# A change to a kernel

A Trainium2 kernel in Tile for eight cores. Each change is traced through the code before it is run; then its result is given, and at the end why.

## The inputs

From the reference program:

~~~python
D_MODEL = 1024
BATCH = 1
SEQ = 512
DEPTH = 2
CHUNK = 64
D_MIX = D_MODEL
GLA_DV = 96
GLA_DK = 48
GLA_WIDTH = 3 * D_MODEL // 8
GLA_HEADS = GLA_WIDTH // GLA_DV
GLA_KEY_WIDTH = GLA_HEADS * GLA_DK
GLA_GATE_RANK = 16
GLA_GATE_TAU = 16.0
CONV_WIDTH = D_MODEL // 4
CONV_KERNEL = 31
ATT_HEAD_DIM = 64
ATT_WIDTH = 3 * D_MODEL // 8
ATT_HEADS = ATT_WIDTH // ATT_HEAD_DIM
ATT_LEFT_CHUNKS = 8
ATT_BAND_CHUNKS = ATT_LEFT_CHUNKS + 1
ATT_BAND = ATT_BAND_CHUNKS * CHUNK
MAX_REL_DIST = 128
N_REL = 2 * MAX_REL_DIST + 1
D_FF = 4 * D_MODEL
EPS = 1e-6
NEG_INF = -1e30
IN_SIZES = (
    GLA_KEY_WIDTH,
    GLA_KEY_WIDTH,
    GLA_WIDTH,
    GLA_WIDTH,
    GLA_GATE_RANK,
    2 * CONV_WIDTH,
    ATT_WIDTH,
    ATT_WIDTH,
    ATT_WIDTH,
)
D_IN = int(sum(IN_SIZES))
IN_SPLITS = [int(s) for s in np.cumsum(IN_SIZES)[:-1]]
kernel_name = "hybrid_gla_conformer_chunkattn_encoder"
_first_inputs = setup_float32
_narrow_inputs = setup_float32
~~~

The reference program's inputs, by name, type and shape, before any split over the cores:

~~~text
x: bfloat16 [1, 512, 1024]
norm_mix: bfloat16 [2, 1024]
w_in: bfloat16 [2, 1024, 2832]
w_gla_gate: bfloat16 [2, 16, 192]
b_gla_gate: bfloat16 [2, 192]
gla_norm: bfloat16 [2, 384]
w_dw: bfloat16 [2, 31, 256]
b_dw: bfloat16 [2, 256]
conv_ln_g: bfloat16 [2, 256]
conv_ln_b: bfloat16 [2, 256]
rel_bias: bfloat16 [2, 6, 257]
w_out: bfloat16 [2, 1024, 1024]
norm_ffn: bfloat16 [2, 1024]
w_up: bfloat16 [2, 1024, 4096]
w_down: bfloat16 [2, 4096, 1024]
norm_final: bfloat16 [1024]
~~~

## The kernel

This version passes the check below. Lines that stand in the diff are not repeated here, as marked.

~~~python
import concourse.bass as bass
from concourse import mybir
BF = mybir.dt.bfloat16
F32 = mybir.dt.float32
ALU = mybir.AluOpType
ACT = mybir.ActivationFunctionType
AX = mybir.AxisListType
EPS = 1e-6
GROUPS = [list(range(8))]
SECT = {"k": (2064, 384), "lu": (1152, 528), "v": (2448, 384), "q": (1680, 384),
        "gqk": (0, 384), "gv": (384, 384), "gg": (768, 384)}
def input_shard_spec():
    ax = ("core_a", "core_b", "hbm")
    return {
        "x": (None, ax, None),
        "w_up": (None, None, ax),
        "w_down": (None, ax, None),
    }
def kernel(tc, ins, outs):
    nc = tc.nc
    V, S, G, T = nc.vector, nc.scalar, nc.gpsimd, nc.tensor
    SYNC = mybir.DependencyInfo(mybir.DependencyClass.Sync, mybir.DependencyReason.DATA)
    erev_d = nc.dram_tensor("erev_scratch", [12, 576], BF)
    def after(dma, inst):
        if inst is not None:
            tc.add_manual_dep(dma.ins, inst.ins.name, SYNC, reason="pace")
    with tc.sbuf_pool(name="const", bufs=1) as cp, \
            tc.sbuf_pool(name="wts", bufs=1) as wp, \
            tc.sbuf_pool(name="work", bufs=1) as sp, \
            tc.psum_pool(name="psa", bufs=4) as pa, \
            tc.psum_pool(name="psb", bufs=3) as pb, \
            tc.psum_pool(name="psw", bufs=1) as pw:
        def A(shape, dt=F32):
            return pa.tile(shape, dt, name="pA", tag="pA")
        def B(shape, dt=F32):
# ... lines 36 to 44 stand in the diff
            d = nc.sync.dma_start(t[:], ins["w_in"][l, :, c0:c0 + n].rearrange("(k p) n -> p k n", p=128))
# ... lines 46 to 53 stand in the diff
            d2 = nc.sync.dma_start(wo[:, 4:9, :], ins["w_out"][l, 384:1024, :].rearrange("(c p) d -> p c d", p=128))
            after(d1, dep)
            after(d2, dep)
            W[l]["out"] = wo
        def load_up(l, dep=None):
            wu = wp.tile([128, 8, 512], BF, name=f"wu{l}")
            after(nc.sync.dma_start(wu[:], ins["w_up"][l].rearrange("(k p) f -> p k f", p=128)), dep)
            W[l]["up"] = wu
        def load_down(l, dep=None):
# ... lines 63 to 85 stand in the diff
                        pattern=[[-1, 128]], channel_multiplier=1)
        wrm = cp.tile([128, 512], BF, name="wrm")
        V.memset(wrm[:], 0.5)
        pwt = pw.tile([128, 512], F32, name="pwt")
        def warm(n):
            for _ in range(n):
                T.matmul(pwt[:], lhsT=ident[:], rhs=wrm[:], start=True, stop=True)
        ones_b = cp.tile([128, 128], BF, name="ones_b")
        V.memset(ones_b[:], 1.0)
        oneslr = cp.tile([128, 128], F32, name="ones256")
        V.memset(oneslr[:], 1.0 / 256)
        o16 = cp.tile([64, 1], F32, name="o16")
        V.memset(o16[:], 1.0 / 16)
# ... lines 99 to 119 stand in the diff
                        pattern=[[0, 1]], channel_multiplier=-1)
        G.affine_select(out=hm[:, 1:2], in_=hm[:, 1:2], compare_op=ALU.is_ge, fill=0.0, base=-48,
                        pattern=[[0, 1]], channel_multiplier=1)
        hms = cp.tile([96, 2], F32, name="hms")
        V.tensor_scalar(hms[:], hm[:], 48.0 ** -0.5, None, op0=ALU.mult)
        lr17 = cp.tile([17, 64], BF, name="lr17")
# ... lines 126 to 133 stand in the diff
        G.memset(tj[:], 1.0)
        G.affine_select(out=tj[:], in_=tj[:], compare_op=ALU.is_gt, fill=0.0, base=0,
                        pattern=[[0, 8], [-1, 8], [1, 8]], channel_multiplier=0)
        G.affine_select(out=tj[:], in_=tj[:], compare_op=ALU.is_ge, fill=0.0, base=0,
                        pattern=[[1, 8], [0, 8], [-1, 8]], channel_multiplier=0)
        tl = cp.tile([96, 8, 8], F32, name="tl")
        G.memset(tl[:], 0.0)
        G.affine_select(out=tl[:], in_=tl[:], compare_op=ALU.is_ge, fill=-1e30, base=0,
                        pattern=[[1, 8], [-1, 8]], channel_multiplier=0)
        mj = cp.tile([96, 8, 8], F32, name="mj")
        G.tensor_copy(mj[:].rearrange("p a b -> p (a b)"),
                      tj[:].rearrange("p c a b -> p (c a b)")[:, bass.ds(pid * 64, 64)])
        ml = cp.tile([96, 8], F32, name="ml")
        G.tensor_copy(ml[:], tl[:].rearrange("p c a -> p (c a)")[:, bass.ds(pid * 8, 8)])
        j2 = cp.tile([128, 128], BF, name="j2")
        G.memset(j2[:], 0.0)
        for base in (-63, -191):
            G.affine_select(out=j2[:], in_=j2[:], compare_op=ALU.not_equal, fill=1.0, base=base,
                            pattern=[[1, 128]], channel_multiplier=1)
# ... lines 153 to 167 stand in the diff
            T.transpose(p1[:], st1[:], ident[0:60, 0:60])
# ... lines 169 to 178 stand in the diff
            V.memset(erev[:], 0.0)
# ... lines 180 to 206 stand in the diff
                inc = cc.remote_dma_broadcast_einops(dst, src, remote_sem=s, repeat="R p f -> S p R f")
                cc.wait_inc(s, inc, acquire=[dst])
            def a2a(dst, src):
                s = sems.pop(0)
                inc = cc.remote_dma_broadcast_einops(dst, src, remote_sem=s, rearrange="R p S f -> S p R f")
                cc.wait_inc(s, inc, acquire=[dst])
            def bc(ap, shape):
                return ap.to_broadcast(shape)
            def rsq(out, in_, which):
                S.activation(out, in_, ACT.Ln, bias=epsc[0:out.shape[0], which:which + 1])
                S.activation(out, out, ACT.Exp, scale=-0.5)
            def sigmoid(out, x, eng):
                xc = out
                eng.tensor_scalar(xc, x, -44.0, None, op0=ALU.max)
                S.activation(xc, xc, ACT.Exp, scale=-1.0)
                S.activation(xc, xc, ACT.Ln, bias=1.0)
                S.activation(xc, xc, ACT.Exp, scale=-1.0)
            def square(h):
                sq = sp.tile([128, 8, 64], BF, name="sq")
                S.activation(sq[:], h[:], ACT.Square)
                return sq
            def sumsq_bc(sq):
                p = B([128, 64])
                for k in range(8):
                    T.matmul(p[:], lhsT=ones_b[:], rhs=sq[:, k, :], start=(k == 0), stop=(k == 7))
# ... lines 232 to 240 stand in the diff
                def projN(out, s, c0, n):
                    for k in range(8):
                        T.matmul(out, lhsT=hg[:, k, :], rhs=w[s][:, k, c0:c0 + n], start=(k == 0), stop=(k == 7))
                pk = B([128, 3, 64])
                for i in range(3):
                    projT(pk[:, i, :], "k", 128 * i, 128)
# ... lines 247 to 258 stand in the diff
                sk = sp.tile([128, 3, 64], BF, name="sk")
                e_sk = V.tensor_tensor(sk[:], pk[:], Rb(128, 3), op=ALU.mult)
# ... lines 261 to 266 stand in the diff
                pu = B([128, 4, 64])
                for i in range(4):
                    projT(pu[:, i, :], "lu", 16 + 128 * i, 128)
                pz = A([64, 192])
                T.matmul(pz[:], lhsT=lr17[:], rhs=wg[l][:], start=True, stop=True)
                az = sp.tile([64, 192], F32, name="az")
                S.activation(az[:], pz[:], ACT.Abs)
                S.activation(az[:], az[:], ACT.Exp, scale=-1.0)
                S.activation(az[:], az[:], ACT.Ln, bias=1.0)
                ut = sp.tile([128, 4, 64], F32, name="ut")
# ... lines 277 to 304 stand in the diff
                for d in range(2):
                    s_ = slice(64 * d, 64 * d + 64)
                    V.scalar_tensor_tensor(qbd[s_, :, s_], pq[s_, :, :], 0.125, bc(R[s_, 0:64].unsqueeze(1), [64, 3, 64]),
                                           op0=ALU.mult, op1=ALU.mult)
                pS = []
                for i in range(3):
                    pS.append(A([128, 512]))
                    T.matmul(pS[i][:], lhsT=j2[:], rhs=bias[l][:, i, :], start=True, stop=False)
                pgk = B([64, 192])
                projN(pgk[:], "gqk", 192, 192)
                kd = sp.tile([64, 192], BF, name="kd")
                V.scalar_tensor_tensor(kd[:], pgk[:], rn[0:64], ed[:], op0=ALU.mult, op1=ALU.mult)
# ... lines 317 to 323 stand in the diff
                for i in range(2):
                    T.matmul(pkv[:, i, :], lhsT=kd[:, 96 * i:96 * i + 96], rhs=gv[:, 192 * i:192 * i + 192],
                             start=True, stop=True)
                t0 = sp.tile([96, 2, 96], F32, name="t0")
                V.tensor_scalar(t0[:], pkv[:, :, 0:96], hm[:, 0:1], None, op0=ALU.mult)
                sg = sp.tile([96, 2, 96], BF, name="sg")
                e_sg = V.scalar_tensor_tensor(sg[:], pkv[:, :, 96:192], hm[:, 1:2], t0[:], op0=ALU.mult, op1=ALU.add)
# ... lines 331 to 336 stand in the diff
                def softmax(i):
                    V.tensor_reduce(nm[i][:], pS[i][:], axis=AX.X, op=ALU.max, negate=True)
                    e = S.activation(pr[i][:], pS[i][:], ACT.Exp, bias=nm[i][:, 0:1], accum_out=rsum[i][:, 0:1])
                    V.reciprocal(rsum[i][:], rsum[i][:])
                    dr = sp.tile([128, 128], BF, name="dr", bufs=3)
                    V.tensor_scalar(dr[:], ident[:], rsum[i][:, 0:1], None, op0=ALU.mult)
                    return dr
                dr = [softmax(0)]
                pgq = B([96, 2, 64])
                for i in range(2):
                    projT(pgq[:, i, :], "gqk", 96 * i, 96)
                qm = sp.tile([96, 2, 2, 64], BF, name="qm")
                for hh in range(2):
                    V.scalar_tensor_tensor(qm[:, :, hh, :], pgq[:], hms[:, hh:hh + 1], Rb(96, 2),
                                           op0=ALU.mult, op1=ALU.mult)
                dr.append(softmax(1))
                pg = B([96, 4, 64])
                for i in range(4):
                    projT(pg[:, i, :], "gg", 96 * i, 96)
# ... lines 356 to 368 stand in the diff
                for i in range(2):
# ... lines 370 to 385 stand in the diff
                def pv_stage(i):
                    pT = A([128, 4, 128])
                    for t in range(4):
                        T.matmul(pT[:, t, :], lhsT=pr[i][:, 128 * t:128 * t + 128], rhs=dr[i][:], start=True, stop=True)
                    PT = sp.tile([128, 4, 128], BF, name="PT", bufs=2)
                    S.copy(PT[:], pT[:])
                    return PT
# ... lines 393 to 399 stand in the diff
                PT0 = pv_stage(0)
                PT1 = pv_stage(1)
                pc = B([128, 2, 64])
                for t in range(2):
                    for k in range(31):
                        T.matmul(pc[:, t, :], lhsT=dg[:, 2 * k + t, :], rhs=hb[:, t, k:k + 64],
                                 start=(k == 0), stop=(k == 30))
                hf = sp.tile([128, 2, 64], F32, name="hf")
                for t in range(2):
                    V.tensor_scalar(hf[:, t, :], pc[:, t, :], prm[:, 40 + 2 * l + t:41 + 2 * l + t], None, op0=ALU.add)
                o_stage(0, PT0)
                pmu = B([128, 64])
                for t in range(2):
                    T.matmul(pmu[:], lhsT=oneslr[:], rhs=hf[:, t, :], start=(t == 0), stop=(t == 1))
                V.tensor_tensor(hf[:], hf[:], bc(pmu[:].unsqueeze(1), [128, 2, 64]), op=ALU.subtract)
                sc = sp.tile([128, 2, 64], F32, name="sc")
                S.activation(sc[:], hf[:], ACT.Square)
                PT2 = pv_stage(2)
                o_stage(1, PT1)
                po = B([96, 4, 64])
                for h in range(4):
                    i, hh = divmod(h, 2)
                    for j in range(8):
                        T.matmul(po[:, h, :], lhsT=rg[:, j, 96 * i:96 * i + 96], rhs=qw[:, i, j, hh, :],
                                 start=(j == 0), stop=(j == 7))
                so = sp.tile([96, 4, 64], BF, name="so")
                S.activation(so[:], po[:], ACT.Square)
                pva = B([128, 64])
                for t in range(2):
                    T.matmul(pva[:], lhsT=oneslr[:], rhs=sc[:, t, :], start=(t == 0), stop=(t == 1))
                rc = sp.tile([128, 64], F32, name="rc")
                rsq(rc[:], pva[:], 2)
                gs = sp.tile([96, 4, 64], F32, name="gs")
                G.tensor_tensor(gs[:], gt[:], eg[:], op=ALU.mult)
                G.tensor_tensor(gs[:], gs[:], bc(prm[0:96, 52 + 4 * l:56 + 4 * l].unsqueeze(2), [96, 4, 64]), op=ALU.mult)
                pso = B([96, 4, 64])
                T.matmul(pso[:], lhsT=ones_b[0:96, 0:96], rhs=so[:], start=True, stop=True)
                ro = sp.tile([96, 4, 64], F32, name="ro")
                rsq(ro[:], pso[:], 1)
                V.tensor_tensor(hf[:], hf[:], bc(rc[:].unsqueeze(1), [128, 2, 64]), op=ALU.mult)
                for t in range(2):
                    V.tensor_scalar(hf[:, t, :], hf[:, t, :], prm[:, 44 + 2 * l + t:45 + 2 * l + t],
                                    prm[:, 48 + 2 * l + t:49 + 2 * l + t], op0=ALU.mult, op1=ALU.add)
                ec = sp.tile([128, 2, 64], F32, name="ec")
                sigmoid(ec[:], hf[:], V)
                V.tensor_tensor(mix_c[:], hf[:], ec[:], op=ALU.mult)
# ... lines 446 to 483 stand in the diff
                    for f in range(4):
# ... lines 485 to 546 stand in the diff
~~~

## The check

Each version is built for the chip and then run in the instruction-level simulator with its race detector on. The run must end, and the outputs must be finite and agree with the reference within bounds. A version can fail by a data race, a semaphore race, a deadlock, NaN or inf, wrong values, a read of memory that it has not written, or a refusal by the build. The simulator fills memory that was never written with NaN and refuses most reads of bytes that still belong to an earlier tile. Tile gives a tile its slot at its first write; tiles of one tag take their slots in the order in which the code first writes them, while other ready work may be reordered; a deadlock over slots is found when the kernel is built.

## Change 1, to the kernel above

~~~diff
--- before.py
+++ after.py
@@ -36,9 +36,9 @@
             return pb.tile(shape, dt, name="pB", tag="pB")
         S.preload_act_table_set("natural_log_exp_and_others")
         xin = sp.tile([64, 1024], BF, name="xin", tag="snd", bufs=2)
-        nc.scalar.dma_start(xin[:], ins["x"][0])
+        nc.sync.dma_start(xin[:], ins["x"][0])
         st0 = cp.tile([16, 128], BF, name="st0")
-        nc.scalar.dma_start(st0[:], ins["norm_mix"][:, :].rearrange("l (k p) -> (l k) p", p=128))
+        nc.sync.dma_start(st0[:], ins["norm_mix"][:, :].rearrange("l (k p) -> (l k) p", p=128))
         def load_sect(l, s, dep=None):
             c0, n = SECT[s]
             t = wp.tile([128, 8, n], BF, name="w_" + s)
@@ -46,8 +46,26 @@
             after(d, dep)
             return t
         W = [dict(), dict()]
-        for s in ("k", "lu", "v"):
-            W[0][s] = load_sect(0, s)
+        W[0]["k"] = load_sect(0, "k")
+        st2 = cp.tile([124, 128], BF, name="st2")
+        nc.sync.dma_start(st2[:], ins["w_dw"][:, :, :].rearrange("l k (t p) -> (l k t) p", p=128))
+        rel = sp.tile([12, 257], BF, name="rel", tag="rl", bufs=2)
+        nc.sync.dma_start(rel[:], ins["rel_bias"][:, :, :].rearrange("l h r -> (l h) r"))
+        W[0]["lu"] = load_sect(0, "lu")
+        wg = []
+        for l in range(2):
+            t = cp.tile([17, 192], BF, name=f"wg{l}")
+            nc.sync.dma_start(t[0:16, :], ins["w_gla_gate"][l])
+            nc.sync.dma_start(t[16:17, :], ins["b_gla_gate"][l:l + 1, :])
+            wg.append(t)
+        W[0]["v"] = load_sect(0, "v")
+        st1 = cp.tile([60, 128], BF, name="st1")
+        V.memset(st1[:], 0.0)
+        nc.sync.dma_start(st1[16:32, :], ins["norm_ffn"][:, :].rearrange("l (k p) -> (l k) p", p=128))
+        nc.sync.dma_start(st1[32:40, :], ins["norm_final"][:].rearrange("(k p) -> k p", p=128))
+        for row, nm in ((40, "b_dw"), (44, "conv_ln_g"), (48, "conv_ln_b")):
+            nc.sync.dma_start(st1[row:row + 4, :], ins[nm][:, :].rearrange("l (k p) -> (l k) p", p=128))
+        nc.sync.dma_start(st1[52:60, 0:96], ins["gla_norm"][:, :].rearrange("l (k p) -> (l k) p", p=96))
         def load_wo(l, dep=None):
             wo = wp.tile([128, 9, 1024], BF, name="wo")
             d1 = nc.sync.dma_start(wo[0:96, 0:4, :], ins["w_out"][l, 0:384, :].rearrange("(c p) d -> p c d", p=96))
@@ -63,23 +81,6 @@
             wd = wp.tile([128, 4, 1024], BF, name=f"wd{l}")
             after(nc.sync.dma_start(wd[:], ins["w_down"][l].rearrange("(f p) d -> p f d", p=128)), dep)
             W[l]["down"] = wd
-        st1 = cp.tile([60, 128], BF, name="st1")
-        V.memset(st1[:], 0.0)
-        nc.scalar.dma_start(st1[16:32, :], ins["norm_ffn"][:, :].rearrange("l (k p) -> (l k) p", p=128))
-        nc.scalar.dma_start(st1[32:40, :], ins["norm_final"][:].rearrange("(k p) -> k p", p=128))
-        for row, nm in ((40, "b_dw"), (44, "conv_ln_g"), (48, "conv_ln_b")):
-            nc.scalar.dma_start(st1[row:row + 4, :], ins[nm][:, :].rearrange("l (k p) -> (l k) p", p=128))
-        nc.scalar.dma_start(st1[52:60, 0:96], ins["gla_norm"][:, :].rearrange("l (k p) -> (l k) p", p=96))
-        st2 = cp.tile([124, 128], BF, name="st2")
-        nc.scalar.dma_start(st2[:], ins["w_dw"][:, :, :].rearrange("l k (t p) -> (l k t) p", p=128))
-        rel = sp.tile([12, 257], BF, name="rel", tag="rl", bufs=2)
-        nc.scalar.dma_start(rel[:], ins["rel_bias"][:, :, :].rearrange("l h r -> (l h) r"))
-        wg = []
-        for l in range(2):
-            t = cp.tile([17, 192], BF, name=f"wg{l}")
-            nc.scalar.dma_start(t[0:16, :], ins["w_gla_gate"][l])
-            nc.scalar.dma_start(t[16:17, :], ins["b_gla_gate"][l:l + 1, :])
-            wg.append(t)
         ident = cp.tile([128, 128], BF, name="ident")
         G.memset(ident[:], 0.0)
         G.affine_select(out=ident[:], in_=ident[:], compare_op=ALU.not_equal, fill=1.0, base=0,
@@ -99,21 +100,11 @@
         epsc = cp.tile([128, 3], F32, name="epsc")
         for i_, e_ in enumerate((1024 * EPS, 96 * EPS, EPS)):
             V.memset(epsc[:, i_:i_ + 1], e_)
-        negone = cp.tile([128, 1], F32, name="negone")
-        V.memset(negone[:], -1.0)
         umat = cp.tile([64, 64], F32, name="umat")
         G.memset(umat[:], 1.0 / 16)
         G.affine_select(out=umat[:], in_=umat[:], compare_op=ALU.is_gt, fill=0.0, base=0,
                         pattern=[[-1, 64]], channel_multiplier=1)
         pid = G.partition_id()
-        tp = cp.tile([128, 8], F32, name="tp")
-        G.memset(tp[:], 1.0)
-        for r in range(8):
-            sgn, base = (-1, 63) if r % 2 == 0 else (1, -64)
-            G.affine_select(out=tp[:, r:r + 1], in_=tp[:, r:r + 1], compare_op=ALU.is_ge, fill=0.0,
-                            base=base, pattern=[[0, 1]], channel_multiplier=sgn)
-        par = cp.tile([128, 1], F32, name="par")
-        G.tensor_copy(par[:], tp[:, bass.ds(pid, 1)])
         hm = cp.tile([96, 2], F32, name="hm")
         G.memset(hm[:], 1.0)
         G.affine_select(out=hm[:, 0:1], in_=hm[:, 0:1], compare_op=ALU.is_ge, fill=0.0, base=47,
@@ -126,8 +117,8 @@
         G.memset(lr17[:], 1.0)
         qbd = cp.tile([128, 3, 128], BF, name="qbd")
         G.memset(qbd[:], 0.0)
-        sm2 = cp.tile([128, 448], BF, name="sm2")
-        G.memset(sm2[:, 384:388], 0.0)
+        sm2 = cp.tile([128, 64], BF, name="sm2")
+        G.memset(sm2[:, 0:4], 0.0)
         halo_all = cp.tile([128, 9, 60], BF, name="halo_all")
         G.memset(halo_all[:, 0, :], 0.0)
         tj = sp.tile([96, 8, 8, 8], F32, name="tj", tag="snd", bufs=2)
@@ -153,15 +144,15 @@
         warm(8)
         gmx = cp.tile([128, 16], F32, name="gmx")
         p0 = B([128, 16], BF)
-        T.transpose(p0[:], st0[:], ident[0:16, 0:16])
-        V.tensor_scalar(gmx[:], p0[:], 32.0, None, op0=ALU.mult)
         hT = sp.tile([128, 8, 64], F32, name="hT", bufs=2)
         px = B([128, 8, 64], BF)
         for k in range(8):
             T.transpose(px[:, k, :], xin[:, 128 * k:128 * k + 128], ident[0:64, 0:64])
         V.tensor_copy(hT[:], px[:])
+        T.transpose(p0[:], st0[:], ident[0:16, 0:16])
+        V.tensor_scalar(gmx[:], p0[:], 32.0, None, op0=ALU.mult)
         prm = cp.tile([128, 60], F32, name="prm")
-        wdw = cp.tile([128, 124], F32, name="wdw")
+        wdw = cp.tile([128, 124], BF, name="wdw")
         bias = [cp.tile([128, 3, 512], BF, name=f"bias{l}") for l in range(2)]
         def setup_params():
             p1 = B([128, 60], BF)
@@ -169,10 +160,11 @@
             V.tensor_copy(prm[:], p1[:])
             V.tensor_scalar(prm[:, 16:40], prm[:, 16:40], 32.0, None, op0=ALU.mult)
             V.tensor_scalar(prm[:, 52:60], prm[:, 52:60], 96.0 ** 0.5, None, op0=ALU.mult)
+        def setup_wdw():
             p2 = B([128, 124], BF)
             T.transpose(p2[:], st2[:], ident[0:124, 0:124])
             V.tensor_copy(wdw[:], p2[:])
-        def setup_bias():
+        def setup_erev():
             erev = sp.tile([12, 576], BF, name="erev", tag="ffh0")
             relc = cp.tile([12, 1], F32, name="relc")
             V.tensor_copy(relc[:], rel[:, 256:257])
@@ -180,27 +172,34 @@
             V.tensor_scalar(erev[:, 0:384], erev[:, 0:384], relc[:, 0:1], None, op0=ALU.add)
             V.tensor_copy(erev[:, 384:575], rel[:, 255:64:-1])
             nc.scalar.dma_start(erev_d[:, :], erev[:])
-            for l in range(2):
-                gext = sp.tile([128, 3, 960], BF, name="gext", tag="qwg")
-                G.memset(gext[:, :, 512:960], -1e30)
-                for hh in range(2):
-                    src = bass.AP(erev_d, (l * 6 + hh) * 576, [[1, 64], [1152, 3], [1, 512]])
-                    nc.scalar.dma_start(gext[64 * hh:64 * hh + 64, :, 0:512], src)
-                G.tensor_copy(bias[l][:], gext[:, :, bass.ds(448 - pid * 64, 512)])
-        def build_diag(l):
+        def setup_bias(l, dep=None):
+            gext = sp.tile([128, 3, 960], BF, name="gext", tag="qwg")
+            G.memset(gext[:, :, 512:960], -1e30)
+            for hh in range(2):
+                src = bass.AP(erev_d, (l * 6 + hh) * 576, [[1, 64], [1152, 3], [1, 512]])
+                after(nc.scalar.dma_start(gext[64 * hh:64 * hh + 64, :, 0:512], src), dep)
+            G.tensor_copy(bias[l][:], gext[:, :, bass.ds(448 - pid * 64, 512)])
+        def build_diag(l, dep=None):
             dg = wp.tile([128, 62, 128], BF, name="diag")
-            for c in range(62):
-                V.tensor_scalar(dg[:, c, :], ident[:], wdw[:, l * 62 + c:l * 62 + c + 1], None, op0=ALU.mult)
+            for c in range(0, 62, 8):
+                n = min(8, 62 - c)
+                e = V.tensor_tensor(dg[:, c:c + n, :], ident[:].unsqueeze(1).to_broadcast([128, n, 128]),
+                                    wdw[:, l * 62 + c:l * 62 + c + n].unsqueeze(2).to_broadcast([128, n, 128]),
+                                    op=ALU.mult)
+                after(e, dep)
             return dg
-        setup_bias()
         rk = cp.tile([128, 8, 192], BF, name="rk")
-        rv = cp.tile([128, 8, 448], BF, name="rv")
+        rv = cp.tile([64, 8, 384], BF, name="rv")
+        rvo = cp.tile([128, 4, 384], BF, name="rvo")
+        rh = cp.tile([128, 8, 64], BF, name="rh")
         rg = cp.tile([96, 8, 192], BF, name="rg")
-        rx = [cp.tile([128, 8, 2, 64], BF, name=f"rx{h}") for h in range(4)]
+        rxx = [cp.tile([128, 2048], BF, name=f"rx{h}") for h in range(2)]
+        rx = [rxx[q // 2][:, 1024 * (q % 2):1024 * (q % 2) + 1024].rearrange("p (r a b) -> p r a b", r=8, a=2)
+              for q in range(4)]
+        fin = [t[:].rearrange("p (r f) -> p r f", r=8) for t in rxx]
         rs = [cp.tile([128, 8, 128], BF, name=f"rs{q}") for q in range(4)]
-        fin_all = cp.tile([128, 8, 512], BF, name="fin_all")
-        shared = [t[:] for t in [rk, rv, rg] + rx + rs + [fin_all]]
-        with tc.collective(replica_groups=GROUPS, shared_outs=shared, sems=23) as cc:
+        shared = [t[:] for t in [rk, rv, rh, rg] + rxx + rs]
+        with tc.collective(replica_groups=GROUPS, shared_outs=shared, sems=27) as cc:
             sems = list(cc.sems)
             def ag(dst, src):
                 s = sems.pop(0)
@@ -232,9 +231,10 @@
                 return p
             for l in range(2):
                 w = W[l]
-                hg = sp.tile([128, 8, 64], BF, name="hg")
-                V.tensor_tensor(hg[:], hT[:], bc(gmx[:, 8 * l:8 * l + 8].unsqueeze(2), [128, 8, 64]), op=ALU.mult)
-                sq = square(hT)
+                if l == 0:
+                    hg = sp.tile([128, 8, 64], BF, name="hg")
+                    V.tensor_tensor(hg[:], hT[:], bc(gmx[:, 0:8].unsqueeze(2), [128, 8, 64]), op=ALU.mult)
+                    sq = square(hT)
                 def projT(out, s, c0, m):
                     for k in range(8):
                         T.matmul(out, lhsT=w[s][:, k, c0:c0 + m], rhs=hg[:, k, :], start=(k == 0), stop=(k == 7))
@@ -247,12 +247,11 @@
                 pss = A([128, 2, 64])
                 for k in range(8):
                     T.matmul(pss[:, 0, :], lhsT=ones_b[:], rhs=sq[:, k, :], start=(k == 0), stop=(k == 7))
-                for d in range(2):
-                    for k in range(8):
-                        T.matmul(pss[64 * d:64 * d + 64, 1, 0:1], lhsT=sq[:, k, :], rhs=ones_b[:, 0:1],
-                                 start=(k == 0), stop=(k == 7))
+                for k in range(8):
+                    T.matmul(pss[0:64, 1, 0:1], lhsT=sq[:, k, :], rhs=ones_b[:, 0:1], start=(k == 0), stop=(k == 7))
                 R = sp.tile([128, 65], F32, name="R")
-                rsq(R[:], pss[:].rearrange("p a b -> p (a b)")[:, 0:65], 0)
+                rsq(R[:, 0:64], pss[:, 0, :], 0)
+                rsq(R[0:64, 64:65], pss[0:64, 1, 0:1], 0)
                 rn = R[:, 64:65]
                 def Rb(p, n):
                     return bc(R[0:p, 0:64].unsqueeze(1), [p, n, 64])
@@ -261,6 +260,11 @@
                 ag(rk[:], sk[:].rearrange("p a b -> p (a b)"))
                 if l == 0:
                     w["q"] = load_sect(0, "q", e_sk)
+                    setup_erev()
+                    setup_bias(0)
+                    setup_wdw()
+                    dg = build_diag(0)
+                    setup_params()
                 plr = B([16, 64])
                 projT(plr[:], "lu", 0, 16)
                 V.tensor_tensor(lr17[0:16, :], plr[:], R[0:16, 0:64], op=ALU.mult)
@@ -277,28 +281,34 @@
                 V.tensor_tensor(ut[:], pu[:], Rb(128, 4), op=ALU.mult)
                 eb = sp.tile([128, 2, 64], F32, name="eb")
                 sigmoid(eb[:], ut[:, 2:4, :], V)
-                pv = B([128, 384])
-                for d in range(2):
-                    projN(pv[64 * d:64 * d + 64, :], "v", 0, 384)
+                pv = B([64, 384])
+                projN(pv[:], "v", 0, 384)
+                sv = sp.tile([64, 384], BF, name="sv")
+                e_sv = S.activation(sv[:], pv[:], ACT.Identity, scale=rn[0:64])
+                ag(rv[:], sv[:])
+                G.tensor_copy(rvo[64:128, :, :], rv[:].rearrange("p (t u) f -> p t u f", u=2)[:, :, 1, :])
                 la = sp.tile([64, 192], F32, name="la")
                 V.scalar_tensor_tensor(la[:], pz[:], 0.0, az[:], op0=ALU.min, op1=ALU.subtract)
                 hb = sp.tile([128, 2, 94], BF, name="hb")
                 V.tensor_tensor(hb[:, :, 30:94], ut[:, 0:2, :], eb[:], op=ALU.mult)
-                G.tensor_copy(sm2[:, 388:448].rearrange("p (a b) -> p a b", a=2), hb[:, :, 64:94])
+                G.tensor_copy(sm2[:, 4:64].rearrange("p (a b) -> p a b", a=2), hb[:, :, 64:94])
                 pd = A([96, 512])
                 for i in range(2):
                     T.matmul(pd[:, 256 + i:257 + i], lhsT=la[:, 96 * i:96 * i + 96], rhs=o16[:], start=True, stop=True)
                 T.matmul(pd[0:64, 0:192], lhsT=umat[:], rhs=la[:], start=True, stop=True)
-                V.tensor_copy(sm2[0:96, 384:386], pd[:, 256:258])
-                V.tensor_tensor(sm2[0:96, 386:388], pd[:, 256:258], sm2[0:96, 384:386], op=ALU.subtract)
+                V.tensor_copy(sm2[0:96, 0:2], pd[:, 256:258])
+                V.tensor_tensor(sm2[0:96, 2:4], pd[:, 256:258], sm2[0:96, 0:2], op=ALU.subtract)
                 ed = sp.tile([64, 192], F32, name="ed")
                 S.activation(ed[:], pd[0:64, 0:192], ACT.Exp)
-                e_sv = V.tensor_scalar(sm2[:, 0:384], pv[:], rn, par[:, 0:1], op0=ALU.mult, op1=ALU.mult)
-                ag(rv[:], sm2[:])
+                ag(rh[:], sm2[:])
                 if l == 0:
                     w["gqk"] = load_sect(0, "gqk", e_sv)
                     w["gv"] = load_sect(0, "gv", e_sv)
                     w["gg"] = load_sect(0, "gg", e_sv)
+                else:
+                    w["gv"] = load_sect(1, "gv", e_sk)
+                    w["gg"] = load_sect(1, "gg", e_sv)
+                    load_wo(1, e_sv)
                 pq = B([128, 3, 64])
                 for i in range(3):
                     projT(pq[:, i, :], "q", 128 * i, 128)
@@ -317,7 +327,7 @@
                 pgv = B([64, 384])
                 projN(pgv[:], "gv", 0, 384)
                 gv = sp.tile([64, 384], BF, name="gv")
-                V.tensor_scalar(gv[:], pgv[:], rn[0:64], None, op0=ALU.mult)
+                S.activation(gv[:], pgv[:], ACT.Identity, scale=rn[0:64])
                 for i in range(3):
                     T.matmul(pS[i][:], lhsT=qbd[:, i, :], rhs=rk[:, :, 64 * i:64 * i + 64], start=False, stop=True)
                 pkv = B([96, 2, 192])
@@ -331,6 +341,10 @@
                 ag(rg[:], sg[:].rearrange("p a b -> p (a b)"))
                 if l == 0:
                     load_wo(0, e_sg)
+                    load_up(0, e_sg)
+                else:
+                    load_up(1, e_sg)
+                    load_down(1, e_sg)
                 nm = [sp.tile([128, 1], F32, name=f"nm{i}") for i in range(3)]
                 pr = [sp.tile([128, 512], BF, name=f"pr{i}") for i in range(3)]
                 rsum = [sp.tile([128, 1], F32, name=f"rsum{i}") for i in range(3)]
@@ -356,13 +370,10 @@
                 gt = sp.tile([96, 4, 64], F32, name="gt")
                 V.tensor_tensor(gt[:], pg[:], Rb(96, 4), op=ALU.mult)
                 eg = sp.tile([96, 4, 64], F32, name="eg")
-                sigmoid(eg[:], gt[:], V)
+                sigmoid(eg[:], gt[:], G)
                 dr.append(softmax(2))
-                if l == 0:
-                    setup_params()
-                    dg = build_diag(0)
                 en = sp.tile([96, 2, 8], F32, name="en")
-                V.tensor_tensor(en[:].rearrange("p a r -> p r a"), rv[0:96, :, 384:386], rv[0:96, :, 386:388],
+                V.tensor_tensor(en[:].rearrange("p a r -> p r a"), rh[0:96, :, 0:2], rh[0:96, :, 2:4],
                                 op=ALU.add)
                 wl = sp.tile([96, 2, 8], F32, name="wl")
                 wt = sp.tile([96, 2, 8, 8], F32, name="wt")
@@ -370,16 +381,17 @@
                     V.tensor_tensor(wt[:, i], mj[:], bc(en[:, i:i + 1, :], [96, 8, 8]), op=ALU.mult)
                 V.tensor_reduce(wl[:], wt[:], axis=AX.X, op=ALU.add)
                 V.tensor_tensor(wl[:], wl[:], bc(ml[:].unsqueeze(1), [96, 2, 8]), op=ALU.add)
-                S.activation(wl[:], wl[:], ACT.Exp)
-                G.tensor_copy(halo_all[:, 1:9, :], rv[:, :, 388:448])
+                wb = sp.tile([96, 2, 8], BF, name="wb")
+                S.activation(wb[:], wl[:], ACT.Exp)
+                G.tensor_copy(halo_all[:, 1:9, :], rh[:, :, 4:64])
                 G.tensor_copy(hb[:, :, 0:30],
                               halo_all[:].rearrange("p r f -> p (r f)")[:, bass.ds(pid * 60, 60)]
                               .rearrange("p (a b) -> p a b", a=2))
                 qw = sp.tile([96, 2, 8, 2, 64], BF, name="qw", tag="qwg")
                 for i in range(2):
-                    for j in range(8):
-                        eng = G if j % 2 else V
-                        eng.tensor_scalar(qw[:, i, j, :, :], qm[:, i, :, :], wl[:, i, j:j + 1], None, op0=ALU.mult)
+                    V.tensor_tensor(qw[:, i].rearrange("p j a b -> p j (a b)"),
+                                    bc(qm[:, i].rearrange("p a b -> p (a b)").unsqueeze(1), [96, 8, 128]),
+                                    bc(wb[:, i, :].unsqueeze(2), [96, 8, 128]), op=ALU.mult)
                 mix_g = sp.tile([96, 4, 64], BF, name="mix_g")
                 mix_c = sp.tile([128, 2, 64], BF, name="mix_c")
                 mix_a = sp.tile([128, 3, 64], BF, name="mix_a")
@@ -393,7 +405,8 @@
                 def o_stage(i, PT):
                     pO = A([128, 128])
                     for r in range(8):
-                        T.matmul(pO[:], lhsT=rv[:, r, 128 * i:128 * i + 128], rhs=PT[:, r // 2, :],
+                        src, p0_ = (rv[:, r], 0) if r % 2 == 0 else (rvo[64:128, r // 2], 64)
+                        T.matmul(pO[:], lhsT=src[:, 128 * i:128 * i + 128], rhs=PT[p0_:p0_ + 64, r // 2, :],
                                  start=(r == 0), stop=(r == 7))
                     V.tensor_copy(mix_a[0:64, i, :], pO[0:64, 0:64])
                     return V.tensor_copy(mix_a[64:128, i, :], pO[64:128, 64:128])
@@ -446,38 +459,36 @@
                 V.tensor_tensor(ro[:], ro[:], gs[:], op=ALU.mult)
                 V.tensor_tensor(mix_g[:], po[:], ro[:], op=ALU.mult)
                 e_ma = o_stage(2, PT2)
-                if l == 0:
-                    load_up(0, e_ma)
                 wo = w["out"]
-                py = A([128, 8, 64])
+                py = [A([128, 2, 64]) for _ in range(4)]
                 h2 = sp.tile([128, 8, 64], F32, name="hT", bufs=2)
                 xs = sp.tile([128, 8, 64], BF, name="xs")
+                for m in range(8):
+                    ms = slice(128 * m, 128 * m + 128)
+                    for c in range(2):
+                        T.matmul(py[m // 2][:, m % 2, :], lhsT=wo[:, 4 + c, ms], rhs=mix_c[:, c, :],
+                                 start=(c == 0), stop=False)
+                    for c in range(3):
+                        T.matmul(py[m // 2][:, m % 2, :], lhsT=wo[:, 6 + c, ms], rhs=mix_a[:, c, :],
+                                 start=False, stop=False)
                 for q in range(4):
                     for m in (2 * q, 2 * q + 1):
                         ms = slice(128 * m, 128 * m + 128)
                         for c in range(4):
-                            T.matmul(py[:, m, :], lhsT=wo[0:96, c, ms], rhs=mix_g[:, c, :], start=(c == 0), stop=False)
-                        for c in range(2):
-                            T.matmul(py[:, m, :], lhsT=wo[:, 4 + c, ms], rhs=mix_c[:, c, :], start=False, stop=False)
-                        for c in range(3):
-                            T.matmul(py[:, m, :], lhsT=wo[:, 6 + c, ms], rhs=mix_a[:, c, :], start=False, stop=(c == 2))
+                            T.matmul(py[q][:, m % 2, :], lhsT=wo[0:96, c, ms], rhs=mix_g[:, c, :],
+                                     start=False, stop=(c == 3))
                     ks = slice(2 * q, 2 * q + 2)
-                    V.tensor_tensor(h2[:, ks, :], hT[:, ks, :], py[:, ks, :], op=ALU.add)
+                    V.tensor_tensor(h2[:, ks, :], hT[:, ks, :], py[q][:], op=ALU.add)
                     e_xs = V.tensor_tensor(xs[:, ks, :], h2[:, ks, :],
                                            bc(prm[:, 16 + 8 * l + 2 * q:18 + 8 * l + 2 * q].unsqueeze(2), [128, 2, 64]),
                                            op=ALU.mult)
-                    ag(rx[q][:].rearrange("p r a b -> p r (a b)"), xs[:, ks, :].rearrange("p a b -> p (a b)"))
+                    ag(rx[q].rearrange("p r a b -> p r (a b)"), xs[:, ks, :].rearrange("p a b -> p (a b)"))
                 hT = h2
                 if l == 0:
                     load_down(0, e_xs)
-                    for s in ("k", "lu", "v", "q"):
-                        W[1][s] = load_sect(1, s, e_xs)
+                    W[1]["k"] = load_sect(1, "k", e_xs)
                 sq2 = square(hT)
-                pss2 = sumsq_bc(sq2)
-                r2 = sp.tile([128, 64], F32, name="r2")
-                V.tensor_scalar(r2[:], pss2[:], 1024 * EPS, None, op0=ALU.add)
-                V.reciprocal(r2[:], r2[:])
-                warm(10)
+                warm(6)
                 wu, wd = w["up"], w["down"]
                 pf = [A([128, 512]) for _ in range(4)]
                 for q in range(4):
@@ -485,62 +496,85 @@
                         for k in range(2):
                             T.matmul(pf[f][:], lhsT=wu[:, 2 * q + k, 128 * f:128 * f + 128],
                                      rhs=rx[q][:, :, k, :], start=(q == 0 and k == 0), stop=(q == 3 and k == 1))
+                pss2 = sumsq_bc(sq2)
+                r2 = sp.tile([128, 64], F32, name="r2")
+                V.tensor_scalar(r2[:], pss2[:], 1024 * EPS, None, op0=ALU.add)
+                V.reciprocal(r2[:], r2[:])
+                if l == 0:
+                    dg = build_diag(1, e_xs)
                 hh_ = []
                 for f in range(4):
                     rl = sp.tile([128, 512], BF, name="rl", bufs=2)
-                    S.activation(rl[:], pf[f][:], ACT.Relu)
+                    e_rl = S.activation(rl[:], pf[f][:], ACT.Relu)
                     h4 = sp.tile([128, 512], BF, name=f"ffh{f}")
-                    e_h4 = V.tensor_tensor(h4[:], rl[:], rl[:], op=ALU.mult)
+                    V.tensor_tensor(h4[:], rl[:], rl[:], op=ALU.mult)
                     hh_.append(h4)
-                if l == 0:
-                    for s in ("gqk", "gv", "gg"):
-                        W[1][s] = load_sect(1, s, e_h4)
-                    dg = build_diag(1)
+                    if l == 0 and f == 0:
+                        W[1]["lu"] = load_sect(1, "lu", e_rl)
+                        W[1]["v"] = load_sect(1, "v", e_rl)
+                if l == 0:
+                    setup_bias(1, e_xs)
                 h3 = sp.tile([128, 8, 64], F32, name="hT", bufs=2)
-                e_s = None
+                pdn = {}
+                def down(ms_):
+                    for m in ms_:
+                        pdn[m] = B([128, 512])
+                    for f in range(4):
+                        for m in ms_:
+                            T.matmul(pdn[m][:], lhsT=wd[:, f, 128 * m:128 * m + 128], rhs=hh_[f][:],
+                                     start=(f == 0), stop=(f == 3))
+                snd = [None] * 4
+                for m in range(8):
+                    q, m2 = divmod(m, 2)
+                    if m == 0:
+                        down((0, 1, 2))
+                    elif m > 2:
+                        down((m,))
+                    if m2 == 0:
+                        snd[q] = sp.tile([128, 8, 2, 64], BF, name="snd", bufs=2)
+                    eng_copy = S.copy if m % 2 == 0 or m == 7 else V.tensor_copy
+                    e_s = eng_copy(snd[q][:, :, m2, :], pdn[m][:].rearrange("p (r t) -> p r t", r=8))
+                    if m2 == 1:
+                        a2a(rs[q][:], snd[q][:].rearrange("p r a b -> p r (a b)"))
+                    if l == 0 and m == 3:
+                        W[1]["q"] = load_sect(1, "q", e_s)
+                if l == 0:
+                    W[1]["gqk"] = load_sect(1, "gqk", e_s)
+                hgn = sp.tile([128, 8, 64], BF, name="hg")
+                sqn = sp.tile([128, 8, 64], BF, name="sq")
+                gcol = gmx[:, 8:16] if l == 0 else prm[:, 32:40]
                 for q in range(4):
-                    snd = sp.tile([128, 8, 2, 64], BF, name="snd", bufs=2)
-                    for m2 in range(2):
-                        m = 2 * q + m2
-                        pdn = B([128, 512])
-                        for f in range(4):
-                            T.matmul(pdn[:], lhsT=wd[:, f, 128 * m:128 * m + 128], rhs=hh_[f][:],
-                                     start=(f == 0), stop=(f == 3))
-                        eng_copy = S.copy if m2 == 0 else V.tensor_copy
-                        e_s = eng_copy(snd[:, :, m2, :], pdn[:].rearrange("p (r t) -> p r t", r=8))
-                    a2a(rs[q][:], snd[:].rearrange("p r a b -> p r (a b)"))
-                if l == 0:
-                    load_wo(1, e_s)
-                    load_up(1, e_s)
-                    load_down(1, e_s)
-                for q in range(4):
-                    if q == 3:
-                        warm(8)
+                    ks = slice(2 * q, 2 * q + 2)
                     pr_ = A([128, 128])
                     for r in range(8):
                         T.matmul(pr_[:], lhsT=ident[:], rhs=rs[q][:, r, :], start=(r == 0), stop=(r == 7))
                     tm = sp.tile([128, 2, 64], F32, name="tm")
                     V.tensor_tensor(tm[:], pr_[:].rearrange("p (a b) -> p a b", a=2),
                                     bc(r2[:].unsqueeze(1), [128, 2, 64]), op=ALU.mult)
-                    V.tensor_tensor(h3[:, 2 * q:2 * q + 2, :], tm[:], hT[:, 2 * q:2 * q + 2, :], op=ALU.add)
-                hT = h3
-            sq = square(hT)
-            pss = sumsq_bc(sq)
-            rstd = sp.tile([128, 64], F32, name="rstd")
-            rsq(rstd[:], pss[:], 0)
-            hgf = sp.tile([128, 8, 64], F32, name="hgf", tag="snd", bufs=2)
-            V.tensor_tensor(hgf[:], hT[:], bc(prm[:, 32:40].unsqueeze(2), [128, 8, 64]), op=ALU.mult)
-            xo = sp.tile([128, 8, 64], BF, name="hg")
-            V.tensor_tensor(xo[:], hgf[:], bc(rstd[:].unsqueeze(1), [128, 8, 64]), op=ALU.mult)
+                    V.tensor_tensor(h3[:, ks, :], tm[:], hT[:, ks, :], op=ALU.add)
+                    S.activation(sqn[:, ks, :], h3[:, ks, :], ACT.Square)
+                    V.tensor_tensor(hgn[:, ks, :], h3[:, ks, :], bc(gcol[:, ks].unsqueeze(2), [128, 2, 64]),
+                                    op=ALU.mult)
+                    if q == 2:
+                        warm(6)
+                hT, hg, sq = h3, hgn, sqn
             pf_ = A([128, 512], BF)
             for k in range(8):
                 d, j = divmod(k, 4)
-                T.transpose(pf_[64 * d:64 * d + 64, 128 * j:128 * j + 128], xo[:, k, :], ident[:])
-            fo = sp.tile([128, 512], BF, name="fo", tag="xs")
-            S.copy(fo[:], pf_[:])
-            ag(fin_all[:], fo[:])
+                T.transpose(pf_[64 * d:64 * d + 64, 128 * j:128 * j + 128], hg[:, k, :], ident[:])
+            pss = B([128, 1])
             for d in range(2):
-                for q in range(2):
+                for k in range(8):
+                    T.matmul(pss[64 * d:64 * d + 64, :], lhsT=sq[:, k, :], rhs=ones_b[:, 0:1],
+                             start=(k == 0), stop=(k == 7))
+            rstd = sp.tile([128, 1], F32, name="rstd")
+            rsq(rstd[:], pss[:], 0)
+            for b in range(2):
+                fo = sp.tile([128, 256], BF, name=f"fo{b}")
+                V.tensor_scalar(fo[:, 0:128], pf_[:, 256 * b:256 * b + 128], rstd[:, 0:1], None, op0=ALU.mult)
+                S.activation(fo[:, 128:256], pf_[:, 256 * b + 128:256 * b + 256], ACT.Identity, scale=rstd[:, 0:1])
+                ag(fin[b], fo[:])
+                for d in range(2):
                     nc.sync.dma_start(
-                        outs[0][0, 256 * q:256 * q + 256, 512 * d:512 * d + 512].rearrange("(r p) f -> p r f", p=64),
-                        fin_all[64 * d:64 * d + 64, 4 * q:4 * q + 4, :])
+                        outs[0][0, :, 512 * d + 256 * b:512 * d + 256 * b + 256].rearrange("(r p) f -> p r f", p=64),
+                        fin[b][64 * d:64 * d + 64, :, :])
~~~

### Trace

**1. The diff, hunk by hunk.**
- - Prologue: the `x`, `norm_mix`, `st1`, `st2`, `rel` and `wg` loads move to `nc.sync`, the last four also earlier in the code; their shapes stay.
- Constants: `negone`, `tp` and `par` go; `sm2` shrinks to [128, 64].
- Setup: `p0` is written after `px`; `wdw` becomes BF; setup is split into functions; `build_diag` works in blocks of 8.
- Shared buffers: `rv` [64,8,384], local `rvo`, new `rh`, `rx` and `fin` as views of two `rxx` tiles, `sems=27`.
- Layer head: `hg` and `sq` are made only at `l == 0`; the row sums cover 64 partitions.
- Values: `sv` is gathered alone, `rvo` is copied, `sm2` goes to `rh`.
- Weight loads are re-paced. Some scalings move to ScalarE, the max in the `eg` sigmoid moves to GpSimd, and `qw` becomes two broadcast multiplies.
- `o_stage` uses K=64 operands from two partition halves.
- Output projection: `py` becomes four A tiles, with the order mix_c, mix_a for all m, then mix_g.
- FFN: `pss2` moves, `down()` opens three banks, and the residual makes the next `hg` and `sq`.
- Tail: transposes before scaling, two `fin` gathers, new output slices.

**2. Semaphore count.** Per layer the gathers are rk, rv, rh, rg (4) and rx (4), with rs (4) as a2a: 12. Two layers use 24 and `fin` uses 2, so 26 pops come from 27. Before, 11·2+1 = 23 matched 23. Now one is left over and no `sems.pop(0)` finds an empty list.

**3. Names and tags in the setup.** `px` is first written before `p0`, so their slots follow that order, and both are drained by VectorE before long. `erev` (tag `ffh0`) comes before `ffh0` in the FFN. On tag `qwg` the order is gext0, qw0, gext1, qw1; gext1's memset needs only that the layer-0 `po` matmuls have read qw0, and these precede it. `bias[0]` is written by `setup_bias(0)` ahead of the `pS` matmuls, and `bias[1]` in layer 0's FFN. `prm` and `dg` are set within `if l == 0` before their readers. Does anything still read `par` or the old `sm2[:, 384:]`? Each printed reader was rewritten.

**4. The reduced statistics.** `R[64:128, 64]` is no longer written. Its readers are `sv` with `rn[0:64]`, `kd` with `rn[0:64]` and `gv` with `rn[0:64]`. `Rb` takes columns 0:64 only. No read touches the unwritten bytes.

**5. Remote reuse of `rxx` as `fin`.** Could a fast core's `fin` gather land on a peer's `rx` while it is still read? The sender needs `rs` from that peer, which comes from `down` over `hh_`, and all of `hh_` needs the `pf` matmuls that read every `rx[q]`. The a2a semaphores carry that order. The same chain covers `rv`, `rh` and `rvo` between layers.

**6. `o_stage`.** Even r uses `rv[:, r]` and PT partitions 0–63; odd r uses `rvo[64:128, r // 2]` and PT partitions 64–127. For r=0, 1, 7 the PT block is r//2 = 0, 0, 3, and `rvo` block 3 is chunk 7, as the `(t u)` split with u=1 gives. The values agree. But all eight matmuls accumulate into one `pO` bank from row tiles at 0 and 64. The Trainium skill's PSUM page says different row tiles may not access one bank at the same time, and that such writes can raise `PSUM_COLLISION`. Nothing printed puts a wait between them. Whether the simulator's detector models two TensorE row tiles is not shown, so this stays possible.

**7. PSUM slots.** Tag pA has four. `py` takes all four, written first in order py[0]..py[3]; pO, pT and the pS tiles before them drain through reads that do not depend on `py`. `pf` then takes four once the `h2` adds have read `py`. Tag pB: `pss2` is drained by `r2`; `down((0, 1, 2))` takes three; m=3 needs one of these three slots, and all three are drained by copies written before it. No cycle.

**8. Accumulation in `py`.** Each `py[q]` is [128, 2, 64] F32: 512 bytes per partition, within one 2 KiB bank. It holds two groups, m=2q in columns 0–63 and m=2q+1 in columns 64–127. Run the first trips:
- m=0, c=0: `start=(c == 0)` clears the bank's bits and writes columns 0–63. c=1 and three mix_a matmuls add. None stops (`stop=False`). Columns 0–63 hold mix_c + mix_a.
- m=1, c=0: start again, on the same `py[0]`, 128 output partitions. What does that start clear? The skill's PSUM page states that the zero region is the whole 2 KiB bank on the written quadrants, bits and not data. So columns 0–63 keep data but lose their bits. Columns 64–127 then accumulate normally.
- Second loop, q=0, m=0, c=0 with `start=False`: bits of columns 0–63 are clear, so the product of mix_g chunk 0 overwrites mix_c + mix_a. c=1..3 add to that.
- m=1: bits of columns 64–127 are still set, so mix_g adds properly.

Middle trip, q=2: m=4 is opened, m=5's start clears its bits, and m=4 is overwritten by mix_g. Last, q=3: m=6 is lost likewise and m=7 is right.

**9. Was this hazard present before?** The old loop issued all nine chunks of one m before the next m's start. A finished group's data survives the clearing of bits, so nothing was lost. The new order leaves m=2q open across the start of m=2q+1. No memset and no omitted start stands between them. The order among the matmuls is program order on TensorE, so no schedule of these dependencies on one tile helps.

**10. Size of the effect.** For m = 0, 2, 4, 6, i.e. half of d_model, `h2` receives only mix_g's share of the projection; the convolution and attention parts (5 of 9 chunks) vanish, in both layers. All numbers stay finite.

**11. Remaining places.** `pss` (both uses), `pd`, `pkv`, `pc`, `po` and `pr_` finish each group before the next start in their bank. `pS` has one group per bank. `pf` and `pdn` hold one group per bank. In the tail, `fo` is scaled by a per-token `rstd` on 64·d halves, matching the transposed layout; column block 512d+256b agrees with chunks 4d+2b and 4d+2b+1. `gcol` for layer 1 is `prm[:, 32:40]`, already scaled by 32.

**12. Weighing.** The bit clearing in `py` is certain on every schedule and, on the chip by the PSUM page, gives finite, large errors. The row-tile overlap in `pO` would be met earlier, but only if the detector counts it. The forecast is wrong values.

Verdict before the run: it gives wrong values (chance of passing: 4 in 100).

### Result

The version failed with a data race.

~~~text
concourse.bass_interp.WorkerRaceCondition: Worker process crashed during simulation: 1 (exit code 1), 2 (exit code 1), 3 (exit code 1), 4 (exit code 1), 5 (exit code 1), 6 (exit code 1), 7 (exit code 1), 8 (exit code 1)
Worker 1 raised bass_rust.PsumBankConflict: PSUM bank conflict (core 0): PE WRITE(pA_671) and the earlier PE WRITE(pA_671) both use PSUM bank 0, partitions 0-31, and nothing orders them: the earlier instruction is PE instruction #361 and engine PE is only synchronized with PE instructions through #359. PSUM collision: two Tensor Engine matmuls from different row tiles (stationary operands at SBUF partitions 0 and 64, tiling mode 64x128) write the same PSUM bank quadrant (partitions 0-127 and 0-127) without ordering. The PE array runs different row tiles of one tiling mode concurrently; on trn2 [cut]
Prior Instruction I-672 :  PE Matmult wait:S[Activation_88]>=17 out=[dt.float32@pA_671_set:[[128, 128], [1, 128]]] in=[dt.bfloat16@PT_596_set:[[512, 64], [1, 128]], dt.bfloat16@rv_227_set:[[3072, 64], [1, 128]]] start_tensor_calc=True stop_tensor_calc=False tile_size=(64, 128) tile_position=(0, 0) ldweights=False  layer=timed_kernel
Current Instruction I-673 :  PE Matmult out=[dt.float32@pA_671_set:[[128, 128], [1, 128]]] in=[dt.bfloat16@PT_596_set+32768:[[512, 64], [1, 128]], dt.bfloat16@rvo_228_set+98304:[[1536, 64], [1, 128]]] start_tensor_calc=False stop_tensor_calc=False tile_size=(64, 128) tile_position=(64, 0) ldweights=False  layer=timed_kernel
Prior Instruction Traceback:
File "kernel.py", line 423, in kernel
o_stage(0, PT0)
File "kernel.py", line 409, in o_stage
T.matmul(pO[:], lhsT=src[:, 128 * i:128 * i + 128], rhs=PT[p0_:p0_ + 64, r // 2, :],
~~~

## Trying a fix

Step 6 found it: I-672 reads `rv` at row 0, I-673 reads `rvo` at row 64, both write `pA_671`, and PE #361 is unordered beyond #359; the message is cut. Filling `rvo`'s lower half permits full-height matmuls. Step 8's `py` fault is mended too.

~~~diff
--- before.py
+++ after.py
@@ -288,4 +288,5 @@
                 ag(rv[:], sv[:])
                 G.tensor_copy(rvo[64:128, :, :], rv[:].rearrange("p (t u) f -> p t u f", u=2)[:, :, 1, :])
+                G.tensor_copy(rvo[0:64, :, :], rv[:].rearrange("p (t u) f -> p t u f", u=2)[:, :, 0, :])
                 la = sp.tile([64, 192], F32, name="la")
                 V.scalar_tensor_tensor(la[:], pz[:], 0.0, az[:], op0=ALU.min, op1=ALU.subtract)
@@ -405,8 +406,7 @@
                 def o_stage(i, PT):
                     pO = A([128, 128])
-                    for r in range(8):
-                        src, p0_ = (rv[:, r], 0) if r % 2 == 0 else (rvo[64:128, r // 2], 64)
-                        T.matmul(pO[:], lhsT=src[:, 128 * i:128 * i + 128], rhs=PT[p0_:p0_ + 64, r // 2, :],
-                                 start=(r == 0), stop=(r == 7))
+                    for t in range(4):
+                        T.matmul(pO[:], lhsT=rvo[:, t, 128 * i:128 * i + 128], rhs=PT[:, t, :],
+                                 start=(t == 0), stop=(t == 3))
                     V.tensor_copy(mix_a[0:64, i, :], pO[0:64, 0:64])
                     return V.tensor_copy(mix_a[64:128, i, :], pO[64:128, 64:128])
@@ -468,5 +468,5 @@
                     for c in range(2):
                         T.matmul(py[m // 2][:, m % 2, :], lhsT=wo[:, 4 + c, ms], rhs=mix_c[:, c, :],
-                                 start=(c == 0), stop=False)
+                                 start=(c == 0 and m % 2 == 0), stop=False)
                     for c in range(3):
                         T.matmul(py[m // 2][:, m % 2, :], lhsT=wo[:, 6 + c, ms], rhs=mix_a[:, c, :],
~~~

Four matmuls over 128 partitions give the same sum as the eight half-height ones and use one row tile. The second copy writes other partitions of `rvo`, needs no new space, and its read of `rv` precedes `o_stage`. In `py` the even group's start leaves the odd columns' bits clear, so the odd group overwrites first and nothing is lost. This rests on queue order. A later race or a bounds miss that this stop hid remains the main risk. Chance of passing: 77 in 100.

The patched version stopped with an error in the simulator.

~~~text
concourse.bass_interp.WorkerFailure: Worker process crashed during simulation: 1 (exit code 1), 2 (exit code 1), 3 (exit code 1), 4 (exit code 1), 5 (exit code 1), 6 (exit code 1), 7 (exit code 1)
Worker 1 raised RuntimeError: I-816: start=False matmul into pA_766 outside an open accumulation group in that PSUM bank (none started, already stopped, or the data belongs to another group): missing start=True?
(The other workers' errors are in this exception's `raised`, and on stderr.)
~~~

### A second try, on top of the first

The first fault is gone: the run passed `o_stage`. The patch to `py` fell short, since it shared one start but left two stops in a bank. Counting from `pA_766` as `py[0]`, the other three `py` tiles, `h2` and `xs` take 767 to 771. The first loop's forty matmuls are I-772 to I-811. The `mix_g` matmuls of m=0 are I-812 to I-815, and I-815 carries `stop=(c == 3)`. I-816 is m=1, c=0 in the same bank, with `start=False`, after that stop; of the message's alternatives this is "already stopped". The openings of the odd columns in the first loop passed. This repair keeps the one group open until the last matmul of its bank, which is m odd, c=3. The same holds for all four `py` tiles.

~~~diff
--- before.py
+++ after.py
@@ -477,5 +477,5 @@
                         for c in range(4):
                             T.matmul(py[q][:, m % 2, :], lhsT=wo[0:96, c, ms], rhs=mix_g[:, c, :],
-                                     start=False, stop=(c == 3))
+                                     start=False, stop=(c == 3 and m % 2 == 1))
                     ks = slice(2 * q, 2 * q + 2)
                     V.tensor_tensor(h2[:, ks, :], hT[:, ks, :], py[q][:], op=ALU.add)
~~~

Each `py` bank now has one start, on the first matmul of the even m, and one stop, on the last of the odd m, before the `h2` add reads both halves. The stop changes no sum. The risks are a simulator that wants a stop on columns 0–63 as well, and later faults in the FFN, the tail or the numerical bounds that no run has reached yet. Nothing printed shows one. Chance of passing: 80 in 100.

The patched version passed the check.

The last run confirms the shared start with a single stop in each `py` bank, and with it the whole patched version, which was not run on a chip. Full-height operands and the single start cure both faults. By the Trainium skill's PSUM page a stop changes nothing on the chip, so the second patch only meets the simulator's rule. Given up is reading even chunks straight from `rv`; no run tested the `start` line alone.

## Why change 1 failed

The deciding rule is in the Trainium skill's PSUM page: row tiles of one tiling mode run concurrently, so software must order their writes to one bank. Tile gives two TensorE instructions queue order only, which does not cover two row tiles. In the kernel before the change `rv` had 128 partitions and each matmul contracted over all of them, one full-height row tile, with `par` zeroing the wrong half.

The second run showed the simulator's rule for `py`: a stop closes the group for the bank, so a matmul without a start may not follow it there, even at other columns. The old loop gave each m its own start and stop, one m after another.

The row-tile fault would also show on a chip: the same page measured error 1004 for such pairs at four or more fp32 columns, and this output has 128. This kernel was not run on one.

The trace in hindsight. Step 6 found the pair, then left it open: "Whether the simulator's detector models two TensorE row tiles is not shown, so this stays possible." Step 12 ranked it below `py` on that doubt. The PSUM page measured such writes into one bank × quadrant to raise the collision, and Tile's bank protection does not reach exactly this pair. `o_stage(0, PT0)` also comes before any `py` matmul, so the collision is met first. The verdict, wrong values, therefore named the wrong kind of failure.

Steps 8 to 10, on `start=(c == 0)` reopening the bank for odd m, stand by the page's zero-region rule, but no run showed the lost sums: the first stopped earlier, and the second already had the shared start. That second run stopped on `stop=(c == 3)` at even m, which the first try had left. The patched version has one start and one stop per `py` tile, and the odd m finds its bits clear.

Step 2's count of 26 pops stands: every line of the kernel is in the listing or in the diff.

To carry over. When a change makes matmuls take their operands from different row tiles, here K=64 at SBUF partitions 0 and 64, check whether they write one PSUM bank and quadrant, at the same columns or not; program order on TensorE does not order row tiles of one tiling mode. When it interleaves two groups in one bank, check the starts and the stops together.
